# A change to a kernel

A Trainium2 kernel in Tile for eight cores. Each change is traced through the code before it is run; then its result is given, and at the end why.

## The inputs

From the reference program:

~~~python
D_MODEL = 1024
BATCH = 1
SEQ = 512
DEPTH = 1
CHUNK = 64
MEM_LEN = 256
MIX_DIM = D_MODEL
GLA_HEADS = 4
GLA_DV = MIX_DIM // 2 // GLA_HEADS
GLA_DK = GLA_DV // 2
GLA_GATE_RANK = 16
GLA_TAU = 16.0
SB_HEADS = 8
SB_HD = MIX_DIM // 2 // SB_HEADS
SB_BLOCK = 128
MEM_HEADS = 4
MEM_HD = D_MODEL // MEM_HEADS
N_EXPERTS = 32
TOP_K = 4
D_EXPERT = D_MODEL
SWIGLU_LIMIT = 7.0
SWIGLU_ALPHA = 1.702
EXPERT_BLOCK = 128
EPS = 1e-5
Q_G = GLA_HEADS * GLA_DK
V_G = GLA_HEADS * GLA_DV
SB_W = SB_HEADS * SB_HD
IN_SPLITS = (Q_G, Q_G, V_G, GLA_GATE_RANK, V_G, SB_W, SB_W, SB_W)
IN_DIM = sum(IN_SPLITS)
IN_OFFSETS = tuple(int(v) for v in np.cumsum(IN_SPLITS)[:-1])
kernel_name = "hybrid_gla_stickbreak_moe_block"
_drawn_inputs = setup_float32
def setup_float32(seed: int = 0) -> dict:
    key = jax.random.key(0)
    ks = jax.random.split(key, 24)
    def nrm(k, shape, scale):
        return jax.random.normal(k, shape, jnp.float32) * scale
    def gain(k, shape):
        return 1.0 + 0.05 * jax.random.normal(k, shape, jnp.float32)
    L = DEPTH
    return {
        'x': nrm(ks[0], (BATCH, SEQ, D_MODEL), 1.0),
        'mem': nrm(ks[1], (BATCH, MEM_LEN, D_MODEL), 1.0),
        'g_mix': gain(ks[2], (L, D_MODEL)),
        'w_in': nrm(ks[3], (L, D_MODEL, IN_DIM), D_MODEL ** -0.5),
        'w_gla_gate': nrm(ks[4], (L, GLA_GATE_RANK, Q_G), GLA_GATE_RANK ** -0.5),
        'b_gla_gate': nrm(ks[5], (L, Q_G), 0.5),
        'g_gla_head': gain(ks[6], (L, GLA_DV)),
        'w_out': nrm(ks[7], (L, MIX_DIM, D_MODEL), MIX_DIM ** -0.5),
        'g_mem_q': gain(ks[8], (L, D_MODEL)),
        'g_mem_kv': gain(ks[9], (L, D_MODEL)),
        'w_mq': nrm(ks[10], (L, D_MODEL, MEM_HEADS * MEM_HD), D_MODEL ** -0.5),
        'w_mk': nrm(ks[11], (L, D_MODEL, MEM_HEADS * MEM_HD), D_MODEL ** -0.5),
        'w_mv': nrm(ks[12], (L, D_MODEL, MEM_HEADS * MEM_HD), D_MODEL ** -0.5),
        'w_mo': nrm(ks[13], (L, MEM_HEADS * MEM_HD, D_MODEL), (MEM_HEADS * MEM_HD) ** -0.5),
        'g_ffn': gain(ks[14], (L, D_MODEL)),
        'w_router': nrm(ks[15], (L, D_MODEL, N_EXPERTS), D_MODEL ** -0.5),
        'b_router': nrm(ks[16], (L, N_EXPERTS), 0.01),
        'w_gu': nrm(ks[17], (L, N_EXPERTS, D_MODEL, 2 * D_EXPERT), D_MODEL ** -0.5),
        'b_gu': nrm(ks[18], (L, N_EXPERTS, 2 * D_EXPERT), 0.02),
        'w_down': nrm(ks[19], (L, N_EXPERTS, D_EXPERT, D_MODEL), D_EXPERT ** -0.5),
        'b_down': nrm(ks[20], (L, N_EXPERTS, D_MODEL), 0.02),
        'g_final': gain(ks[21], (D_MODEL,)),
    }
def setup_float32(seed=0):
    import zlib
    import numpy as np
    out = dict(_drawn_inputs(seed))
    spreads = {}
    factors = {'b_gu': 5.846, 'b_down': 6.682}
    for name, (base, spread) in spreads.items():
        noise = np.random.default_rng([zlib.crc32(name.encode()), seed]).standard_normal(out[name].shape)
        drawn = base * np.exp(spread * noise) if base else spread * noise
        out[name] = __import__('jax').numpy.asarray(drawn.astype(out[name].dtype))
    for name, factor in factors.items():
        out[name] = (out[name] * factor).astype(out[name].dtype)
    return out
def setup_inputs():
    return {k: jnp.asarray(v).astype(jnp.bfloat16) for k, v in setup_float32(0).items()}
~~~

## The kernel

This version passes the check below. Lines that stand in the diff are not repeated here, as marked.

~~~python
import concourse.bass as bass
import concourse.tile as tile
from concourse import mybir
ACT = mybir.ActivationFunctionType
OP = mybir.AluOpType
AX = mybir.AxisListType
BF = mybir.dt.bfloat16
F32 = mybir.dt.float32
I32 = mybir.dt.int32
GROUPS = [list(range(8))]
CAP = 96
EPS = 1e-5
STAGE = None
# ... lines 14 to 19 stand in the diff
        "b_gu": (None, c, None),
        "w_down": (None, c, None, None),
    }
def kernel(tc, ins, outs):
    nc = tc.nc
    out = outs[0]
# ... lines 26 to 32 stand in the diff
    const = st.enter_context(tc.tile_pool(name="const", bufs=1, side="left"))
    wexp = st.enter_context(tc.tile_pool(name="wexp", bufs=1, side="left"))
    psum = st.enter_context(tc.tile_pool(name="psum", bufs=8, space=bass.MemoryType.PSUM))
    def ps(shape=None, dt=F32):
        t = psum.tile([128, 512] if dt == F32 else [128, 1024], dt, tag="b", name="b")
        return t
    ident = const.tile([128, 128], BF, name="ident")
    G.memset(ident[:], 0.0)
    G.affine_select(out=ident[:], in_=ident[:], pattern=[[-1, 128]], compare_op=OP.not_equal, fill=1.0, base=0, channel_multiplier=1)
    trin = const.tile([128, 128], BF, name="trin")
    G.memset(trin[:], -1.0)
    G.affine_select(out=trin[:], in_=trin[:], pattern=[[-1, 128]], compare_op=OP.is_ge, fill=0.0, base=0, channel_multiplier=1)
    negm = const.tile([128, 128], BF, name="negm")
    G.memset(negm[:], 0.0)
    G.affine_select(out=negm[:], in_=negm[:], pattern=[[1, 128]], compare_op=OP.is_gt, fill=-1e30, base=0, channel_multiplier=-1)
    gt = const.tile([128, 128], BF, name="gt")
    G.memset(gt[:], -1.0 / 16)
    G.affine_select(out=gt[:], in_=gt[:], pattern=[[-1, 128]], compare_op=OP.is_gt, fill=0.0, base=0, channel_multiplier=1)
    G.memset(gt[64:128, 0:64], 0.0)
    ustr = const.tile([128, 128], BF, name="ustr")
    G.memset(ustr[:], 1.0)
    G.affine_select(out=ustr[:], in_=ustr[:], pattern=[[1, 128]], compare_op=OP.is_gt, fill=0.0, base=0, channel_multiplier=-1)
    nones = const.tile([128, 128], BF, name="nones")
    V.memset(nones[:], -1.0)
    ones = const.tile([128, 128], BF, name="ones")
    V.memset(ones[:], 1.0)
    ind = const.tile([128, 2], BF, name="ind")
    V.memset(ind[:], 0.0)
    V.memset(ind[0:64, 0:1], -1.0 / 16)
    V.memset(ind[64:128, 1:2], -1.0 / 16)
    fold = const.tile([128, 128], F32, name="fold")
    G.memset(fold[:], 0.0)
    for b in (0, 64, -64):
        G.affine_select(out=fold[:], in_=fold[:], pattern=[[-1, 128]], compare_op=OP.not_equal, fill=1.0, base=b, channel_multiplier=1)
    selb = const.tile([128, 16], F32, name="selb")
    V.tensor_reduce(out=selb[:], in_=ident[:].rearrange("q (r p) -> q p r", r=8), axis=AX.X, op=OP.add)
    sel = const.tile([128, 4, 64], BF, name="sel")
    V.memset(sel[:], 0.0)
    for j in range(4):
        V.tensor_copy(sel[:, j, j * 16:(j + 1) * 16], selb[:])
    ioti = const.tile([128, CAP], I32, name="ioti")
    G.iota(ioti[:], pattern=[[1, CAP]], base=0, channel_multiplier=0)
    iota = const.tile([128, CAP], BF, name="iota")
    V.tensor_copy(iota[:], ioti[:])
    mhalf = const.tile([128, 1], F32, name="mhalf")
# ... lines 78 to 86 stand in the diff
    bdn = const.tile([32, 1024], BF, name="bdn")
    dense = ExitStack()
    dp = dense.enter_context(tc.tile_pool(name="dense", bufs=1, side="left"))
    mid = ExitStack()
    bp = mid.enter_context(tc.tile_pool(name="mid", bufs=1, side="right"))
    def dtile(shape, dt, name, tag=None):
        return dp.tile(shape, dt, name=name, tag=tag or name)
# ... lines 94 to 167 stand in the diff
    load_expert(0, gu_w[0], dn_w[0])
    def evac_dump(ap, p0, rows, cols):
        nc.sync.dma_start(out=out[0, p0:p0 + rows, 0:cols], in_=ap)
    def close():
# ... lines 172 to 253 stand in the diff
    for c in range(4):
        mm(pd[0:64, 256 + 2 * c:258 + 2 * c], spg[:, c, :], ind[:])
    fdec = dtile([128, 256], F32, "fdec")
    S.activation(out=fdec[:], in_=pd[:, 0:256], func=ACT.Exp)
# ... lines 258 to 291 stand in the diff
    sq = dtile([128, 512], BF, "sq")
# ... lines 293 to 312 stand in the diff
        mm(pk[:, 0:256], wmk[:, k, :], mT[:, k, :], k == 0, k == 7)
    for mt in range(2):
        for k in range(8):
            mm(pk[:, 256 + mt * 128:384 + mt * 128], mT[:, k, mt * 128:(mt + 1) * 128], wmv[:, k, :], k == 0, k == 7)
    S.copy(out=kv[:], in_=pk[:])
    kvR = btile([128, 8, 512], BF, "kvR")
    with tc.collective(replica_groups=GROUPS, shared_outs=[kvR[:]], sems=1) as cc:
        (rs,) = cc.sems
        inc = cc.remote_dma_broadcast_einops(kvR[:], kv[:], remote_sem=rs, repeat="R p f -> S p R f")
        cc.wait_inc(rs, inc, acquire=[kvR[:]])
# ... lines 323 to 336 stand in the diff
        ss = bp.tile([128, 1], F32, tag="ss", name="ss", bufs=4)
        S.activation(out=junk[:], in_=xt[:], func=ACT.Square, accum_out=ss[:])
        pf = ps()
        mm(pf[:, 0:1], fold[:], ss[:])
        r = const.tile([128, 1], F32, name=nm)
        V.tensor_scalar(out=r[:], in0=pf[:, 0:1], scalar1=1.0 / 1024, scalar2=EPS, op0=OP.mult, op1=OP.add)
        G.tensor_tensor(out=r[:], in0=r[:], in1=mhalf[:], op=OP.pow)
        return r
    def transp(src, nm):
        p = ps(dt=BF)
        for c in range(4):
            T.transpose(p[:, c * 128:(c + 1) * 128], src[:, c * 128:(c + 1) * 128], ident[:])
# ... lines 349 to 355 stand in the diff
    h2 = btile([128, 512], BF, "h2")
    V.scalar_tensor_tensor(out=h2[:], in0=x2[:], scalar=r2[:], in1=gmq[:], op0=OP.mult, op1=OP.mult)
    h2T = transp(h2, "h2T")
    pq = ps()
    for jt in range(8):
        for k in range(8):
            mm(pq[:, jt * 64:(jt + 1) * 64], wmq[:, k, jt * 128:(jt + 1) * 128], h2T[:, k % 4, k // 4, :], k == 0, k == 7)
    qmT = btile([128, 8, 64], BF, "qmT")
    S.activation(out=qmT[:], in_=pq[:].rearrange("p (j t) -> p j t", j=8), func=ACT.Copy, scale=1.0 / 16)
    pS = ps()
    for i in range(2):
        for kk in range(2):
            for hp in range(2):
                jt = 2 * (hp * 2 + i) + kk
                mm(pS[hp * 64:(hp + 1) * 64, i * 256:(i + 1) * 256], qmT[:, jt, :], kvR[:, jt, 0:256], kk == 0, kk == 1, skip=True)
    nmx = btile([128, 2], F32, "nmx")
    V.tensor_reduce(out=nmx[:], in_=pS[:].rearrange("p (i m) -> p i m", i=2), axis=AX.X, op=OP.max, negate=True)
    pe = btile([128, 2, 256], BF, "pe")
    ls = btile([128, 2], F32, "ls")
    for i in range(2):
        S.activation(out=pe[:, i, :], in_=pS[:, i * 256:(i + 1) * 256], func=ACT.Exp, bias=nmx[:, i:i + 1], accum_out=ls[:, i:i + 1])
    V.reciprocal(out=ls[:], in_=ls[:])
    pn = btile([128, 2, 256], BF, "pn")
    for i in range(2):
        V.tensor_scalar(out=pn[:, i, :], in0=pe[:, i, :], scalar1=ls[:, i:i + 1], scalar2=None, op0=OP.mult)
    pp = ps(dt=BF)
    for i in range(2):
        for mt in range(2):
            o_ = (i * 2 + mt) * 128
            T.transpose(pp[:, o_:o_ + 128], pn[:, i, mt * 128:(mt + 1) * 128], ident[:])
    pT = btile([128, 4, 128], BF, "pT")
    S.copy(out=pT[:], in_=pp[:, 0:512].rearrange("p (a t) -> p a t", a=4))
    pv = ps()
    for jt in range(8):
        hd_ = jt // 2
        hp, i = hd_ // 2, hd_ % 2
        for mt in range(2):
# ... lines 393 to 399 stand in the diff
        d = btile([128, 512], BF, "dump")
        V.tensor_copy(d[:], x3[:])
        evac_dump(d[:], 0, 128, 512)
        d2 = btile([128, 512], BF, "dump2")
        V.tensor_copy(d2[:], x2[:])
        evac_dump(d2[:], 128, 128, 512)
        late.close()
        mid.close()
        st.close()
        return
    r3 = rstd_of(x3, "r3")
    h3f = btile([128, 512], F32, "h3f")
    V.scalar_tensor_tensor(out=h3f[:], in0=x3[:], scalar=r3[:], in1=gff[:], op0=OP.mult, op1=OP.mult)
    h3 = btile([128, 512], BF, "h3")
    S.copy(out=h3[:], in_=h3f[:])
    with tc.collective(replica_groups=GROUPS, shared_outs=[hall[:]], sems=1) as cc:
        (rs,) = cc.sems
        inc = cc.remote_dma_broadcast_einops(hall[:], h3[:], remote_sem=rs, repeat="R (a p) f -> S (R p) a f", sizes={"a": 8})
        cc.wait_inc(rs, inc, acquire=[hall[:]])
    h3l = btile([128, 512], BF, "h3l")
    V.tensor_tensor(out=h3l[:], in0=h3f[:], in1=h3[:], op=OP.subtract)
    hTh = transp(h3, "hTh")
    hTl = transp(h3l, "hTl")
    pl = ps()
    for k in range(8):
        mm(pl[0:64, 0:32], hTh[:, k % 4, k // 4, :], wr[:, k, :], k == 0, False)
    for k in range(8):
        mm(pl[0:64, 0:32], hTl[:, k % 4, k // 4, :], wr[:, k, :], False, False)
    mm(pl[0:64, 0:32], ones[0:1, 0:64], br[:], False, True)
    lg = btile([64, 32], F32, "lg")
    V.tensor_copy(lg[:], pl[0:64, 0:32])
    top = btile([64, 8], F32, "top")
    V.max(out=top[:], in_=lg[:])
    nt = btile([64, 1], F32, "nt")
    V.tensor_scalar(out=nt[:], in0=top[:, 0:1], scalar1=-1.0, scalar2=None, op0=OP.mult)
    eg = btile([64, 32], F32, "eg")
    S.activation(out=eg[:], in_=lg[:], func=ACT.Exp, bias=nt[:])
    em = btile([64, 32], F32, "em")
    gs = btile([64, 1], F32, "gs")
    V.scalar_tensor_tensor(out=em[:], in0=lg[:], scalar=top[:, 3:4], in1=eg[:], op0=OP.is_ge, op1=OP.mult, accum_out=gs[:])
    V.reciprocal(out=gs[:], in_=gs[:])
    gates = btile([64, 32], F32, "gates")
    V.tensor_scalar(out=gates[:], in0=em[:], scalar1=gs[:], scalar2=None, op0=OP.mult)
    with tc.collective(replica_groups=GROUPS, shared_outs=[gall[:]], sems=1) as cc:
        (rs,) = cc.sems
        inc = cc.remote_dma_broadcast_einops(gall[:], gates[:], remote_sem=rs, rearrange="R (j p) (S e) -> S (R p) j e", sizes={"j": 4, "e": 4})
        cc.wait_inc(rs, inc, acquire=[gall[:]])
    gb = btile([64, 32], BF, "gb")
    V.tensor_copy(gb[:], gates[:])
    pgt = ps(dt=BF)
    T.transpose(pgt[0:32, 0:64], gb[:], ident[0:64, 0:64])
    gbT = btile([32, 64], BF, "gbT")
    V.tensor_copy(gbT[:], pgt[0:32, 0:64])
    pbd = ps()
    for h in range(2):
        mm(pbd[h * 64:(h + 1) * 64, :], gbT[:], bdn[:, h * 512:(h + 1) * 512], True, True, skip=True)
    V.tensor_tensor(out=x3b[:], in0=pbd[:], in1=x3[:], op=OP.add)
    mid.close()
    lp = late.enter_context(tc.tile_pool(name="late2", bufs=1, side="right", reuse_waits="tile"))
    gu_w[2] = lp.tile([128, 8, 2048], BF, name="gu2")
    dn_w[2] = lp.tile([128, 8, 1024], BF, name="dn2")
    load_expert(2, gu_w[2], dn_w[2])
    S.preload_act_table_set("exp_and_others")
    msk = lp1.tile([128, 4, 4], BF, name="msk")
    V.tensor_scalar(out=msk[:], in0=gall[:], scalar1=0.0, scalar2=None, op0=OP.is_gt)
    thou = lp1.tile([1, 16], BF, name="thou")
    V.memset(thou[:], 1024.0)
    pp_ = ps()
    pos = pp_[:, 0:16].rearrange("p (j e) -> p j e", j=4)
    mm(pp_[:, 0:16], ones[0:1, :], thou[:], True, True)
    mm(pp_[:, 0:16], ustr[:], msk[:].rearrange("p j e -> p (j e)"), False, True, skip=True)
    for j in range(3):
        for j2 in range(j + 1, 4):
            mm(pos[:, j2, :], ones[:], msk[:, j, :], False, True, skip=True)
    posm = lp1.tile([128, 4, 4], F32, name="posm")
    V.scalar_tensor_tensor(out=posm[:], in0=msk[:], scalar=-1024.0, in1=pos, op0=OP.mult, op1=OP.add)
    P = lp.tile([128, 4, 4, CAP], BF, name="P")
    Pw = lp.tile([128, 4, 4, CAP], BF, name="Pw")
# ... lines 478 to 486 stand in the diff
            dn_w[3] = wexp.tile([128, 8, 1024], BF, tag="dn", name="dn")
            load_expert(3, gu_w[3], dn_w[3])
        gu, dn = gu_w[e], dn_w[e]
        hT = lp1.tile([128, 8, CAP], BF, tag="hT", name="hT", bufs=2)
        for q in range(2):
            pH = ps()
            for c in range(4):
                for j in range(4):
                    mm(pH[:, c * CAP:(c + 1) * CAP], hall[:, q * 4 + j, c * 128:(c + 1) * 128], P[:, e, j, :], j == 0, j == 3)
            S.copy(out=hT[:, q * 4:(q + 1) * 4, :], in_=pH[:, 0:4 * CAP].rearrange("p (c s) -> p c s", c=4))
        for j in range(4):
            V.tensor_scalar(out=Pw[:, e, j, :], in0=iota[:], scalar1=posm[:, j, e:e + 1], scalar2=gall[:, j, e:e + 1], op0=OP.is_equal, op1=OP.mult)
        actT = lp1.tile([128, 8, CAP], BF, tag="actT", name="actT", bufs=2)
        for q in range(2):
            gc = lp1.tile([128, 4, CAP], F32, tag="gc", name="gc", bufs=1)
            lc = lp1.tile([128, 4, CAP], F32, tag="lc", name="lc", bufs=1)
            for part_ in range(2):
                pG = ps()
                for c in range(4):
                    ft = part_ * 8 + q * 4 + c
                    for k in range(8):
                        mm(pG[:, c * CAP:(c + 1) * CAP], gu[:, k, ft * 128:(ft + 1) * 128], hT[:, k, :], k == 0, k == 7)
                for c in range(4):
                    ft = part_ * 8 + q * 4 + c
                    b = (bgT if part_ == 0 else bgl)[:, e * 16 + ft:e * 16 + ft + 1]
                    V.tensor_scalar(out=(gc if part_ == 0 else lc)[:, c, :], in0=pG[:, c * CAP:(c + 1) * CAP], scalar1=b, scalar2=7.0 + part_, op0=OP.add, op1=OP.min)
            tn = lp1.tile([128, 4, CAP], F32, tag="tn", name="tn", bufs=1)
            S.activation(out=tn[:], in_=gc[:], func=ACT.Tanh, scale=0.851)
            V.scalar_tensor_tensor(out=lc[:], in0=lc[:], scalar=-6.0, in1=gc[:], op0=OP.max, op1=OP.mult)
            V.tensor_scalar(out=tn[:], in0=tn[:], scalar1=1.0, scalar2=0.5, op0=OP.add, op1=OP.mult)
            V.tensor_tensor(out=actT[:, q * 4:(q + 1) * 4, :], in0=tn[:], in1=lc[:], op=OP.mult)
        for h in range(2):
            pY = ps()
            for f in range(8):
                mm(pY[0:CAP, :], actT[:, f, :], dn[:, f, h * 512:(h + 1) * 512], f == 0, f == 7)
            S.copy(out=y[:, e, h * 512:(h + 1) * 512], in_=pY[0:CAP, :])
        pPT = ps(dt=BF)
        for j in range(4):
            T.transpose(pPT[0:CAP, j * 128:(j + 1) * 128], Pw[:, e, j, :], ident[:])
        S.copy(out=PT[:, e, :], in_=pPT[0:CAP, 0:512])
    for j in range(4):
        for h in range(2):
            pc = ps()
            for e in range(4):
                mm(pc[:], PT[:, e, j * 128:(j + 1) * 128], y[:, e, h * 512:(h + 1) * 512], e == 0, e == 3)
            if h == 0:
# ... lines 533 to 539 stand in the diff
            inc = cc.remote_dma_broadcast_einops(recv[:, j, :], part[:, j, :], remote_sem=cc.sems[j], rearrange="R (S p) f -> S (R p) f")
        for j in range(4):
            cc.wait_inc(cc.sems[j], inc, acquire=[recv[:, j, :]])
    pR = ps()
    for j in range(4):
        for h in range(2):
            mm(pR[h * 64:(h + 1) * 64, :], sel[:, j, :], recv[:, j, h * 512:(h + 1) * 512], j == 0, j == 3, skip=True)
    x4 = lp.tile([128, 512], F32, name="x4")
    V.tensor_tensor(out=x4[:], in0=pR[:], in1=x3b[:], op=OP.add)
    jk = lp.tile([128, 512], BF, name="jk")
    ss4 = lp.tile([128, 1], F32, name="ss4")
    S.activation(out=jk[:], in_=x4[:], func=ACT.Square, accum_out=ss4[:])
    pf = ps()
    mm(pf[:, 0:1], fold[:], ss4[:])
    r4 = lp.tile([128, 1], F32, name="r4")
    V.tensor_scalar(out=r4[:], in0=pf[:, 0:1], scalar1=1.0 / 1024, scalar2=EPS, op0=OP.mult, op1=OP.add)
# ... lines 556 to 562 stand in the diff
        cc.wait_inc(rs, inc, acquire=[fin[:]])
    ov = out[0].rearrange("(r t) (h f) -> h t r f", t=64, h=2)
    nc.sync.dma_start(out=ov[0], in_=fin[0:64, :, :])
    nc.scalar.dma_start(out=ov[1], in_=fin[64:128, :, :])
    late.close()
    st.close()
~~~

## The check

Each version is built for the chip and then run in the instruction-level simulator with its race detector on. The run must end, and the outputs must be finite and agree with the reference within bounds. A version can fail by a data race, a semaphore race, a deadlock, NaN or inf, wrong values, a read of memory that it has not written, or a refusal by the build. The simulator fills memory that was never written with NaN and refuses most reads of bytes that still belong to an earlier tile. Tile gives a tile its slot at its first write; tiles of one tag take their slots in the order in which the code first writes them, while other ready work may be reordered; a deadlock over slots is found when the kernel is built.

## Change 1, to the kernel above

~~~diff
--- before.py
+++ after.py
@@ -14,6 +14,7 @@
 def input_shard_spec():
     c = ("core_a", "core_b", "hbm")
     return {
+        "w_in": (None, c, None),
         "w_mk": (None, None, c),
         "w_mv": (None, None, c),
         "w_gu": (None, c, None, None),
@@ -26,7 +27,6 @@
     V, S, G, T = nc.vector, nc.scalar, nc.gpsimd, nc.tensor
     def mm(o, l, r, start=True, stop=True, skip=False):
         return T.matmul(o, l, r, start=start, stop=stop, skip_group_check=skip)
-    pid = nc.sync.partition_id()
     from contextlib import ExitStack
     st = ExitStack()
     st.enter_context(tc.manual_schedule(engines={mybir.EngineType.Activation}))
@@ -78,9 +78,7 @@
     V.memset(mhalf[:], -0.5)
     epst = const.tile([128, 1], F32, name="epst")
     V.memset(epst[:], EPS)
-    x3b = const.tile([128, 512], F32, name="x3b")
     gfin = const.tile([128, 512], BF, name="gfin")
-    hall = const.tile([128, 8, 512], BF, tag="hall", name="hall")
     gall = const.tile([128, 4, 4], F32, name="gall")
     bgT = const.tile([128, 64], F32, name="bgT")
     bgl = const.tile([128, 64], F32, name="bgl")
@@ -94,74 +92,74 @@
     def btile(shape, dt, name, tag=None):
         return bp.tile(shape, dt, name=name, tag=tag or name)
     X = ins["x"][0]
-    W = ins["w_in"][0]
-    x_sb = dtile([128, 4, 1024], BF, "x_sb", "x8")
-    gmix = dtile([128, 1024], BF, "gmix", "gmix")
-    S.dma_start(out=gmix[:], in_=ins["g_mix"][0].partition_broadcast(128))
+    oc = None
+    bulk = []
+    def load(o, i):
+        d = nc.sync.dma_start(out=o, in_=i)
+        if len(bulk) >= 4:
+            tc.add_manual_dep(d.ins, bulk[-4].ins.name, mybir.DependencyInfo(mybir.DependencyClass.Sync, mybir.DependencyReason.DATA), reason="bulk")
+        bulk.append(d)
+        return d
+    ident_f = dtile([128, 128], F32, "ident_f")
+    V.tensor_copy(ident_f[:], ident[:])
+    st1 = btile([128, 8192], BF, "st1", "wmq")
+    st2 = btile([128, 8192], BF, "st2", "wout")
+    w_raw = st1[:, 0:3088]
+    x_sb = st1[:, 4096:8192].rearrange("p (c d) -> p c d", c=4)
+    stA = st2[:, 0:2048].rearrange("p (s c) -> p s c", s=8)
+    stB = st2[:, 2048:4608].rearrange("p (s c) -> p s c", s=8)
+    g8 = dtile([8, 128], BF, "g8")
+    wgate = dtile([16, 256], BF, "wgate")
+    nc.sync.dma_start(out=w_raw[:, 1552:3088], in_=ins["w_in"][0][:, 1552:3088])
+    S.dma_start(out=w_raw[:, 0:1552], in_=ins["w_in"][0][:, 0:1552])
     for c in range(4):
         nc.sync.dma_start(out=x_sb[:, c, :], in_=X[c * 128:(c + 1) * 128, :])
-    wA = dtile([128, 8, 128], BF, "wA")
-    wB = dtile([128, 8, 128], BF, "wB")
-    wC = dtile([128, 8, 320], BF, "wC")
-    wglr = dtile([128, 8, 16], BF, "wglr")
-    wgate = dtile([16, 64], BF, "wgate")
-    bgate = dtile([1, 64], BF, "bgate")
-    hd = (pid // 2) * 64
+    S.dma_start(out=g8[:], in_=ins["g_mix"][0].rearrange("(k p) -> k p", p=128))
+    S.dma_start(out=wgate[:], in_=ins["w_gla_gate"][0])
+    S.preload_act_table_set("softplus")
+    pid = nc.sync.partition_id()
     oc = pid * 64
-    other = (pid + 1 - (pid % 2) * 2) * 64
-    def wcols(base, n=64):
-        return W[:, bass.ds(base, n)].rearrange("(k p) c -> p k c", p=128)
-    S.dma_start(out=wglr[:], in_=W[:, 1024:1040].rearrange("(k p) c -> p k c", p=128))
-    nc.sync.dma_start(out=wA[:, :, 0:64], in_=wcols(oc + 1552))
-    nc.sync.dma_start(out=wA[:, :, 64:128], in_=wcols(oc + 2064))
-    nc.sync.dma_start(out=wgate[:], in_=ins["w_gla_gate"][0][:, bass.ds(hd, 64)])
-    nc.sync.dma_start(out=bgate[:], in_=ins["b_gla_gate"][0:1, bass.ds(hd, 64)])
-    nc.sync.dma_start(out=wC[:, :, 0:64], in_=wcols(oc + 2576))
-    nc.sync.dma_start(out=wC[:, :, 64:128], in_=wcols(hd + 256))
-    nc.sync.dma_start(out=wC[:, :, 128:192], in_=wcols(oc + 512))
-    nc.sync.dma_start(out=wC[:, :, 192:256], in_=wcols(other + 512))
-    nc.sync.dma_start(out=wB[:, :, 0:64], in_=wcols(oc + 1040))
-    nc.sync.dma_start(out=wB[:, :, 64:128], in_=wcols(hd))
+    bgate = dtile([128, 64], BF, "bgate")
+    nc.sync.dma_start(out=bgate[:], in_=ins["b_gla_gate"][0][bass.ds((pid // 2) * 64, 64)].partition_broadcast(128))
     ghead = dtile([64, 1], BF, "ghead")
     nc.sync.dma_start(out=ghead[:], in_=ins["g_gla_head"][0][bass.ds((pid % 2) * 64, 64)].unsqueeze(1))
-    mem_sb = dtile([128, 2, 1024], BF, "mem_sb", "m4")
+    mem_sb = dtile([128, 2, 1024], BF, "mem_sb")
     gkv = dtile([128, 1024], BF, "gkv")
-    S.dma_start(out=mem_sb[:], in_=ins["mem"][0].rearrange("(c p) d -> p c d", p=128))
-    S.dma_start(out=gkv[:], in_=ins["g_mem_kv"][0].partition_broadcast(128))
+    load(mem_sb[:], ins["mem"][0].rearrange("(c p) d -> p c d", p=128))
+    load(gkv[:], ins["g_mem_kv"][0].partition_broadcast(128))
     wmk = dtile([128, 8, 128], BF, "wmk")
     wmv = dtile([128, 8, 128], BF, "wmv")
-    nc.sync.dma_start(out=wmk[:], in_=ins["w_mk"][0].rearrange("(k p) c -> p k c", p=128))
-    nc.sync.dma_start(out=wmv[:], in_=ins["w_mv"][0].rearrange("(k p) c -> p k c", p=128))
-    wout = btile([128, 8, 1024], BF, "wout")
-    wo = ins["w_out"][0]
-    nc.sync.dma_start(out=wout[0:64, :, :], in_=wo[0:512, :].rearrange("(r p) n -> p r n", p=64))
-    nc.sync.dma_start(out=wout[64:128, :, :], in_=wo[512:1024, :].rearrange("(r p) n -> p r n", p=64))
+    load(wmk[:], ins["w_mk"][0].rearrange("(p k) c -> p k c", k=8))
+    load(wmv[:], ins["w_mv"][0].rearrange("(p k) c -> p k c", k=8))
     xres = btile([128, 512], BF, "xres")
     for h in range(2):
         nc.sync.dma_start(out=xres[h * 64:(h + 1) * 64, :], in_=X[bass.ds(oc, 64), h * 512:(h + 1) * 512])
     gmq = btile([128, 512], BF, "gmq")
     gff = btile([128, 512], BF, "gff")
-    for t_, nm in ((gmq, "g_mem_q"), (gff, "g_ffn")):
+    for t_, gs_ in ((gmq, ins["g_mem_q"][0]), (gff, ins["g_ffn"][0]), (gfin, ins["g_final"])):
         for h in range(2):
-            nc.sync.dma_start(out=t_[h * 64:(h + 1) * 64, :], in_=ins[nm][0][h * 512:(h + 1) * 512].partition_broadcast(64))
-    for h in range(2):
-        nc.sync.dma_start(out=gfin[h * 64:(h + 1) * 64, :], in_=ins["g_final"][h * 512:(h + 1) * 512].partition_broadcast(64))
-    wmq = btile([128, 8, 1024], BF, "wmq")
-    nc.sync.dma_start(out=wmq[:], in_=ins["w_mq"][0].rearrange("(k p) n -> p k n", p=128))
-    wmo = btile([128, 8, 1024], BF, "wmo")
-    nc.sync.dma_start(out=wmo[:], in_=ins["w_mo"][0].rearrange("(k p) n -> p k n", p=128))
+            load(t_[h * 64:(h + 1) * 64, :], gs_[h * 512:(h + 1) * 512].partition_broadcast(64))
     wr = btile([128, 8, 32], BF, "wr")
-    nc.sync.dma_start(out=wr[:], in_=ins["w_router"][0].rearrange("(k p) e -> p k e", p=128))
+    load(wr[:], ins["w_router"][0].rearrange("(k p) e -> p k e", p=128))
     br = btile([1, 32], BF, "br")
-    nc.sync.dma_start(out=br[:], in_=ins["b_router"][0:1, :])
+    load(br[:], ins["b_router"][0:1, :])
     bgu_r = dtile([64, 128], BF, "bgu_r")
-    nc.sync.dma_start(out=bgu_r[:], in_=ins["b_gu"][0].rearrange("e (f p) -> (e f) p", p=128))
-    nc.sync.dma_start(out=bdn[:], in_=ins["b_down"][0])
+    load(bgu_r[:], ins["b_gu"][0].rearrange("e (f p) -> (e f) p", p=128))
+    load(bdn[:], ins["b_down"][0])
+    wout = btile([128, 8, 1024], BF, "wout", "wout")
+    wo = ins["w_out"][0]
+    for q in range(2):
+        for h in range(2):
+            load(wout[h * 64:(h + 1) * 64, 4 * q:4 * q + 4, :], wo[h * 512 + q * 256:h * 512 + (q + 1) * 256, :].rearrange("(r p) n -> p r n", p=64))
+    wmq = btile([128, 8, 1024], BF, "wmq", "wmq")
+    def load_rows(t_, src):
+        for q in range(4):
+            load(t_[:, 2 * q:2 * q + 2, :], src[q * 256:(q + 1) * 256, :].rearrange("(k p) n -> p k n", p=128))
+    load_rows(wmq, ins["w_mq"][0])
     def load_expert(e, gu_t, dn_t):
-        for q in range(4):
-            nc.sync.dma_start(out=gu_t[:, 2 * q:2 * q + 2, :], in_=ins["w_gu"][0, e][q * 256:(q + 1) * 256, :].rearrange("(k p) n -> p k n", p=128))
-        for q in range(2):
-            nc.sync.dma_start(out=dn_t[:, 4 * q:4 * q + 4, :], in_=ins["w_down"][0, e][q * 512:(q + 1) * 512, :].rearrange("(k p) n -> p k n", p=128))
+        for q in range(8):
+            load(gu_t[:, q, :], ins["w_gu"][0, e][q * 128:(q + 1) * 128, :])
+        load_rows(dn_t, ins["w_down"][0, e])
     gu_w, dn_w = {}, {}
     gu_w[0] = wexp.tile([128, 8, 2048], BF, tag="gu", name="gu")
     dn_w[0] = wexp.tile([128, 8, 1024], BF, tag="dn", name="dn")
@@ -172,82 +170,111 @@
         dense.close()
         mid.close()
         st.close()
-    xnT = dtile([128, 8, 512], BF, "xnT")
+    pg = ps(dt=BF)
+    T.transpose(pg[0:16, 0:128], w_raw[:, 1024:1040], ident[:])
+    wglT = dtile([16, 128], BF, "wglT")
+    V.tensor_copy(wglT[:], pg[0:16, 0:128])
+    pw = ps()
+    mm(pw[:, 0:256], wglT[:], wgate[:])
+    V.tensor_copy(stA[:, :, 0:192].rearrange("p s (a c) -> p a s c", a=3), w_raw[:, 1552:3088].rearrange("p (a s c) -> p a s c", a=3, s=8))
+    for d in range(2):
+        V.tensor_copy(stA[:, d::2, 192:256], w_raw[:, 256:512].rearrange("p (s c) -> p s c", s=4))
+    S.copy(out=stB[:, :, 0:64], in_=w_raw[:, 512:1024].rearrange("p (s c) -> p s c", s=8))
+    vgx = w_raw[:, 512:1024].rearrange("p (s d c) -> p s d c", d=2, c=64)
+    for d in range(2):
+        V.tensor_copy(stB[:, d::2, 64:128], vgx[:, :, 1 - d, :])
+        S.copy(out=stB[:, d::2, 256:320], in_=w_raw[:, 0:256].rearrange("p (s c) -> p s c", s=4))
+        V.tensor_copy(stB[:, d::2, 128:192], pw[:, 0:256].rearrange("p (s c) -> p s c", s=4))
+    S.copy(out=stB[:, :, 192:256], in_=w_raw[:, 1040:1552].rearrange("p (s c) -> p s c", s=8))
+    wA = dtile([128, 8, 256], BF, "wA")
+    wB = dtile([128, 8, 320], BF, "wB")
+    with tc.collective(replica_groups=GROUPS, shared_outs=[wA[:], wB[:]], sems=2) as cc:
+        inc = cc.remote_dma_broadcast_einops(wA[:], stA, remote_sem=cc.sems[0], rearrange="R p S c -> S p R c")
+        inc2 = cc.remote_dma_broadcast_einops(wB[:], stB, remote_sem=cc.sems[1], rearrange="R p S c -> S p R c")
+        cc.wait_inc(cc.sems[0], inc, acquire=[wA[:]])
+        cc.wait_inc(cc.sems[1], inc2, acquire=[wB[:]])
+    pgm = ps(dt=BF)
+    T.transpose(pgm[:, 0:8], g8[:], ident[0:8, 0:8])
+    gm = dtile([128, 8], F32, "gm")
+    V.tensor_copy(gm[:], pgm[:, 0:8])
+    gm1 = dtile([128, 8], F32, "gm1")
+    V.tensor_scalar(out=gm1[:], in0=pgm[:, 0:8], scalar1=-1.0, scalar2=None, op0=OP.add)
+    xT = dtile([128, 8, 512], BF, "xT")
+    ss = dtile([128, 4], F32, "ssx")
+    rx = dtile([128, 4], F32, "rx")
+    prb = ps()
     for c in range(4):
-        junk = dp.tile([128, 1024], BF, tag="junk", name="junk", bufs=1)
-        ss = dp.tile([128, 1], F32, tag="ss", name="ss", bufs=4)
-        S.activation(out=junk[:], in_=x_sb[:, c, :], func=ACT.Square, accum_out=ss[:])
-        r = dp.tile([128, 1], F32, tag="r", name="r", bufs=4)
-        V.tensor_scalar(out=r[:], in0=ss[:], scalar1=1.0 / 1024, scalar2=EPS, op0=OP.mult, op1=OP.add)
-        G.tensor_tensor(out=r[:], in0=r[:], in1=mhalf[:], op=OP.pow)
-        xn = dp.tile([128, 1024], BF, tag="xn", name="xn", bufs=2)
-        V.scalar_tensor_tensor(out=xn[:], in0=x_sb[:, c, :], scalar=r[:], in1=gmix[:], op0=OP.mult, op1=OP.mult)
         pt = ps(dt=BF)
         for k in range(8):
-            T.transpose(pt[:, k * 128:(k + 1) * 128], xn[:, k * 128:(k + 1) * 128], ident[:])
-        S.copy(out=xnT[:, :, c * 128:(c + 1) * 128], in_=pt[:].rearrange("p (k t) -> p k t", k=8))
-    mT = dtile([128, 8, 256], BF, "mT")
-    for c in range(2):
+            T.transpose(pt[:, k * 128:(k + 1) * 128], x_sb[:, c, k * 128:(k + 1) * 128], ident[:])
+        S.copy(out=xT[:, :, c * 128:(c + 1) * 128], in_=pt[:].rearrange("p (k t) -> p k t", k=8))
         junk = dp.tile([128, 1024], BF, tag="junk", name="junk", bufs=1)
-        ss = dp.tile([128, 1], F32, tag="ss", name="ss", bufs=4)
-        S.activation(out=junk[:], in_=mem_sb[:, c, :], func=ACT.Square, accum_out=ss[:])
-        r = dp.tile([128, 1], F32, tag="r", name="r", bufs=4)
-        V.tensor_scalar(out=r[:], in0=ss[:], scalar1=1.0 / 1024, scalar2=EPS, op0=OP.mult, op1=OP.add)
-        G.tensor_tensor(out=r[:], in0=r[:], in1=mhalf[:], op=OP.pow)
-        xn = dp.tile([128, 1024], BF, tag="xn", name="xn", bufs=2)
-        V.scalar_tensor_tensor(out=xn[:], in0=mem_sb[:, c, :], scalar=r[:], in1=gkv[:], op0=OP.mult, op1=OP.mult)
-        pt = ps(dt=BF)
-        for k in range(8):
-            T.transpose(pt[:, k * 128:(k + 1) * 128], xn[:, k * 128:(k + 1) * 128], ident[:])
-        S.copy(out=mT[:, :, c * 128:(c + 1) * 128], in_=pt[:].rearrange("p (k t) -> p k t", k=8))
-    pg = ps(dt=BF)
+        S.activation(out=junk[:], in_=x_sb[:, c, :], func=ACT.Square, accum_out=ss[:, c:c + 1])
+    xg = dtile([128, 8, 512], BF, "xg", "xg")
+    xd = dtile([128, 8, 512], BF, "xd", "xd")
     for k in range(8):
-        T.transpose(pg[0:16, k * 128:(k + 1) * 128], wglr[:, k, :], ident[:])
-    wglT = dtile([16, 1024], BF, "wglT")
-    V.tensor_copy(wglT[:], pg[0:16, :])
-    pw = ps()
+        V.tensor_scalar(out=xg[:, k, :], in0=xT[:, k, :], scalar1=gm[:, k:k + 1], scalar2=None, op0=OP.mult)
+    V.tensor_scalar(out=rx[:], in0=ss[:], scalar1=1.0 / 1024, scalar2=EPS, op0=OP.mult, op1=OP.add)
+    G.tensor_tensor(out=rx[:], in0=rx[:], in1=mhalf[:].to_broadcast([128, 4]), op=OP.pow)
     for k in range(8):
-        mm(pw[:, k * 64:(k + 1) * 64], wglT[:, k * 128:(k + 1) * 128], wgate[:])
-    V.tensor_copy(wC[:, :, 256:320], pw[:].rearrange("p (k c) -> p k c", k=8))
+        V.tensor_scalar(out=xd[:, k, :], in0=xT[:, k, :], scalar1=gm1[:, k:k + 1], scalar2=None, op0=OP.mult)
+    for c in range(4):
+        mm(prb[:, c * 128:(c + 1) * 128], rx[:, c:c + 1].to_broadcast([128, 128]), ident_f[:])
+    rbc = dtile([128, 512], F32, "rbc")
+    S.copy(out=rbc[:], in_=prb[:])
     gh2 = dtile([64, 1], F32, "gh2")
     V.tensor_scalar(out=gh2[:], in0=ghead[:], scalar1=1.0, scalar2=None, op0=OP.mult)
-    pb = ps(dt=BF)
-    T.transpose(pb[:, 0:64], bgu_r[:], ident[0:64, 0:64])
-    V.tensor_copy(bgT[:], pb[:, 0:64])
-    V.tensor_scalar(out=bgl[:], in0=pb[:, 0:64], scalar1=1.0, scalar2=None, op0=OP.add)
     pA = ps()
     for k in range(8):
-        mm(pA[:], wA[:, k, :], xnT[:, k, :], k == 0, k == 7)
+        mm(pA[:], wA[:, k, 0:128], xg[:, k, :], k == 0, k == 7)
     qsT = dtile([64, 512], BF, "qsT")
     ksT = dtile([64, 512], BF, "ksT")
-    S.activation(out=qsT[:], in_=pA[0:64, :], func=ACT.Copy, scale=0.125)
-    V.tensor_copy(ksT[:], pA[64:128, :])
-    vkv = dtile([128, 4, 256], BF, "vkv")
-    spg = dtile([128, 4, 64], BF, "spg")
-    for c in range(4):
+    V.scalar_tensor_tensor(out=qsT[:], in0=pA[0:64, :], scalar=0.125, in1=rbc[0:64, :], op0=OP.mult, op1=OP.mult)
+    V.tensor_tensor(out=ksT[:], in0=pA[64:128, :], in1=rbc[64:128, :], op=OP.mult)
+    vv = dtile([128, 4, 192], BF, "vv")
+    kgf = dtile([128, 4, 64], F32, "kgf")
+    glg = dtile([128, 4, 64], F32, "glg")
+    def proj_c(c):
         pC = ps()
+        first = True
+        for xx in (xT, xd):
+            for k in range(8):
+                l = xx[:, k, c * 128:(c + 1) * 128]
+                mm(pC[:, 0:128], l, wA[:, k, 128:256], first, True, skip=not first)
+                first = False
+                mm(pC[:, 128:256], l, wB[:, k, 0:128], False, True, skip=True)
         for k in range(8):
-            mm(pC[:, 0:320], xnT[:, k, c * 128:(c + 1) * 128], wC[:, k, :], k == 0, k == 7)
-        mm(pC[:, 256:320], ones[0:1, :], bgate[:], False, True, skip=True)
-        S.activation(out=spg[:, c, :], in_=pC[:, 256:320], func=ACT.Softplus, scale=-1.0)
-        V.tensor_copy(vkv[:, c, :], pC[:, 0:256])
+            mm(pC[:, 256:320], xg[:, k, c * 128:(c + 1) * 128], wB[:, k, 128:192], False, True, skip=True)
+        V.scalar_tensor_tensor(out=glg[:, c, :], in0=pC[:, 256:320], scalar=rx[:, c:c + 1], in1=bgate[:], op0=OP.mult, op1=OP.add)
+        V.tensor_scalar(out=kgf[:, c, :], in0=pC[:, 64:128], scalar1=rx[:, c:c + 1], scalar2=None, op0=OP.mult)
+        V.tensor_scalar(out=vv[:, c, 64:192], in0=pC[:, 128:256], scalar1=rx[:, c:c + 1], scalar2=None, op0=OP.mult)
+        V.tensor_scalar(out=vv[:, c, 0:64], in0=pC[:, 0:64], scalar1=rx[:, c:c + 1], scalar2=None, op0=OP.mult)
+    proj_c(0)
     zt = []
-    spAT = dtile([128, 2, 4, 512], BF, "spAT", "x8")
-    sp = spAT[:, 0]
+    sph = dtile([128, 2, 4, 512], BF, "sph")
     for i in range(4):
         z = ps()
         zt.append(z)
         mm(z[:, i * 128:512], ksT[:, i * 128:(i + 1) * 128], qsT[:, i * 128:512], True, True)
         mm(z[:, i * 128:(i + 1) * 128], ident[:], negm[:], False, True, skip=True)
-        S.activation(out=sp[:, i, i * 128:512], in_=z[:, i * 128:512], func=ACT.Softplus)
+        spf = dp.tile([128, 512], F32, tag="spf", name="spf", bufs=2)
+        S.activation(out=spf[:, i * 128:512], in_=z[:, i * 128:512], func=ACT.Softplus)
+        V.tensor_copy(sph[:, 0, i, i * 128:512], spf[:, i * 128:512])
+        V.tensor_tensor(out=sph[:, 1, i, i * 128:512], in0=spf[:, i * 128:512], in1=sph[:, 0, i, i * 128:512], op=OP.subtract)
+    for c in range(1, 4):
+        proj_c(c)
+    spg = dtile([128, 4, 64], BF, "spg")
+    S.activation(out=spg[:], in_=glg[:], func=ACT.Softplus, scale=-1.0)
     pB = ps()
-    for k in range(8):
-        mm(pB[:], wB[:, k, :], xnT[:, k, :], k == 0, k == 7)
+    for xx in (xT, xd):
+        for k in range(8):
+            mm(pB[:], wB[:, k, 192:320], xx[:, k, :], k == 0 and xx is xT, k == 7 and xx is xd)
+    rgs = dtile([64, 512], F32, "rgs")
+    V.tensor_tensor(out=rgs[:], in0=pB[0:64, :], in1=rbc[0:64, :], op=OP.mult)
     qgT = dtile([64, 512], BF, "qgT")
-    V.tensor_scalar(out=qgT[:], in0=pB[64:128, :], scalar1=0.125, scalar2=None, op0=OP.mult)
-    for i in range(3, -1, -1):
-        for j in range(i, 4):
-            mm(zt[i][:, j * 128:512], trin[:] if j == i else nones[:], sp[:, j, j * 128:512], False, True, skip=True)
+    V.scalar_tensor_tensor(out=qgT[:], in0=pB[64:128, :], scalar=0.125, in1=rbc[64:128, :], op0=OP.mult, op1=OP.mult)
+    spr = dtile([64, 512], F32, "spr")
+    S.activation(out=spr[:], in_=rgs[:], func=ACT.Softplus, scale=-1.0)
     S.preload_act_table_set("natural_log_exp_and_others")
     pd = ps()
     mm(pd[:, 0:256], gt[:], spg[:].rearrange("p c d -> p (c d)"))
@@ -258,34 +285,31 @@
     dec = dtile([64, 8], F32, "dec")
     S.activation(out=dec[:], in_=pd[0:64, 256:264], func=ACT.Exp)
     kdec = dtile([128, 4, 64], BF, "kdec")
-    V.tensor_tensor(out=kdec[:], in0=vkv[:, :, 64:128], in1=fdec[:].rearrange("p (c d) -> p c d", c=4), op=OP.mult)
-    AT = spAT[:, 1]
-    for i in range(4):
+    V.tensor_tensor(out=kdec[:], in0=kgf[:], in1=fdec[:].rearrange("p (c d) -> p c d", c=4), op=OP.mult)
+    for i in range(3, -1, -1):
+        for j in range(i, 4):
+            for hl in range(2):
+                mm(zt[i][:, j * 128:512], trin[:] if j == i else nones[:], sph[:, hl, j, j * 128:512], False, True, skip=True)
+    AT = dtile([128, 4, 512], BF, "AT", "xg")
+    for i in (3, 2, 1, 0):
         S.activation(out=AT[:, i, i * 128:512], in_=zt[i][:, i * 128:512], func=ACT.Exp)
-    oT = dtile([128, 512], BF, "oT")
-    po = ps()
-    for i in range(4):
-        mm(po[64:128, i * 128:512], vkv[:, i, 0:64], AT[:, i, i * 128:512], i == 0, True, skip=True)
-    V.tensor_copy(oT[64:128, :], po[64:128, :])
-    th = dp.tile([64, 512], F32, name="th", tag="xn", bufs=2)
-    S.activation(out=th[:], in_=pB[0:64, :], func=ACT.Exp, scale=-1.0)
-    V.tensor_scalar(out=th[:], in0=th[:], scalar1=1.0, scalar2=None, op0=OP.add)
-    V.reciprocal(out=th[:], in_=th[:])
-    sg = dp.tile([64, 512], F32, name="sg", tag="xn", bufs=2)
-    V.tensor_tensor(out=sg[:], in0=th[:], in1=pB[0:64, :], op=OP.mult)
+    oh = dtile([128, 8, 2, 64], BF, "oh")
     pU = [ps(), ps()]
     for n in range(8):
         c, b = n // 2, (n % 2) * 64
-        mm(pU[n % 2][0:64, c * 128:(c + 1) * 128], kdec[b:b + 64, c, :], vkv[b:b + 64, c, 128:256])
-    stf = dtile([64, 8, 128], F32, "stf", "m4")
-    stb = dtile([64, 8, 128], BF, "stb", "junk")
+        mm(pU[n % 2][0:64, c * 128:(c + 1) * 128], kdec[b:b + 64, c, :], vv[b:b + 64, c, 64:192])
+    stf = dtile([64, 8, 128], F32, "stf", "wA")
+    stb = dtile([64, 8, 128], BF, "stb")
     for n in range(8):
         u = pU[n % 2][0:64, (n // 2) * 128:(n // 2 + 1) * 128]
         if n == 0:
             V.tensor_copy(stf[:, 0, :], u)
         else:
             V.scalar_tensor_tensor(out=stf[:, n, :], in0=stf[:, n - 1, :], scalar=dec[:, n:n + 1], in1=u, op0=OP.mult, op1=OP.add)
-        G.tensor_copy(out=stb[:, n, :], in_=stf[:, n, :])
+        S.copy(out=stb[:, n, :], in_=stf[:, n, :])
+    po = ps()
+    for n_, i in enumerate((0, 3, 2, 1)):
+        mm(po[64:128, i * 128:512], vv[:, i, 0:64], AT[:, i, i * 128:512], n_ == 0, True, skip=True)
     pog = ps()
     for n in range(8):
         mm(pog[:, n * 64:(n + 1) * 64], stb[:, n, :], qgT[:, n * 64:(n + 1) * 64])
@@ -293,20 +317,46 @@
     S.activation(out=sq[:], in_=pog[:], func=ACT.Square)
     pss = ps()
     mm(pss[0:64, :], ones[:, 0:64], sq[:])
-    rg = dtile([64, 512], F32, "rg", "gmix")
+    V.tensor_tensor(out=rgs[:], in0=pog[0:64, :], in1=rgs[:], op=OP.mult)
+    rg = dp.tile([64, 512], F32, tag="spf", name="rg", bufs=2)
     S.activation(out=rg[:], in_=pss[0:64, :], func=ACT.Ln, scale=1.0 / 128, bias=epst[0:64, :])
-    S.activation(out=rg[:], in_=rg[:], func=ACT.Exp, scale=-0.5)
-    V.tensor_tensor(out=rg[:], in0=rg[:], in1=pog[0:64, :], op=OP.mult)
-    V.scalar_tensor_tensor(out=oT[0:64, :], in0=rg[:], scalar=gh2[:], in1=sg[:], op0=OP.mult, op1=OP.mult)
+    V.scalar_tensor_tensor(out=rg[:], in0=rg[:], scalar=0.5, in1=spr[:], op0=OP.mult, op1=OP.add)
+    S.activation(out=rg[:], in_=rg[:], func=ACT.Exp, scale=-1.0)
+    of = dtile([128, 512], F32, "of")
+    S.copy(out=of[64:128, :], in_=po[64:128, :])
+    V.scalar_tensor_tensor(out=of[0:64, :], in0=rgs[:], scalar=gh2[:], in1=rg[:], op0=OP.mult, op1=OP.mult)
+    ofv = of[:].rearrange("p (s t) -> p s t", s=8)
+    V.tensor_copy(oh[:, :, 0, :], ofv)
+    V.tensor_tensor(out=oh[:, :, 1, :], in0=ofv, in1=oh[:, :, 0, :], op=OP.subtract)
     if STAGE == "oT":
-        evac_dump(oT[:], 0, 128, 512)
+        od = dtile([128, 512], BF, "od")
+        V.tensor_copy(od[:], of[:])
+        evac_dump(od[:], 0, 128, 512)
         close()
         return
-    oR = btile([128, 8, 64], BF, "oR")
+    oR = btile([128, 8, 128], BF, "oR")
     with tc.collective(replica_groups=GROUPS, shared_outs=[oR[:]], sems=1) as cc:
         (rs,) = cc.sems
-        inc = cc.remote_dma_broadcast_einops(oR[:], oT[:].rearrange("p (s t) -> p s t", s=8), remote_sem=rs, rearrange="R p S t -> S p R t")
+        inc = cc.remote_dma_broadcast_einops(oR[:], oh[:].rearrange("p s a t -> p s (a t)"), remote_sem=rs, rearrange="R p S t -> S p R t")
         cc.wait_inc(rs, inc, acquire=[oR[:]])
+    mT = dtile([128, 8, 256], BF, "mT", "xd")
+    for c in range(2):
+        junk = dp.tile([128, 1024], BF, tag="junk", name="junk", bufs=1)
+        ss = dp.tile([128, 1], F32, tag="ss", name="ss", bufs=2)
+        S.activation(out=junk[:], in_=mem_sb[:, c, :], func=ACT.Square, accum_out=ss[:])
+        r = dp.tile([128, 1], F32, tag="r", name="r", bufs=2)
+        V.tensor_scalar(out=r[:], in0=ss[:], scalar1=1.0 / 1024, scalar2=EPS, op0=OP.mult, op1=OP.add)
+        G.tensor_tensor(out=r[:], in0=r[:], in1=mhalf[:], op=OP.pow)
+        xn = dp.tile([128, 1024], BF, tag="xn", name="xn", bufs=2)
+        V.scalar_tensor_tensor(out=xn[:], in0=mem_sb[:, c, :], scalar=r[:], in1=gkv[:], op0=OP.mult, op1=OP.mult)
+        pt = ps(dt=BF)
+        for k in range(8):
+            T.transpose(pt[:, k * 128:(k + 1) * 128], xn[:, k::8], ident[:])
+        S.copy(out=mT[:, :, c * 128:(c + 1) * 128], in_=pt[:].rearrange("p (k t) -> p k t", k=8))
+    pb = ps(dt=BF)
+    T.transpose(pb[:, 0:64], bgu_r[:], ident[0:64, 0:64])
+    V.tensor_copy(bgT[:], pb[:, 0:64])
+    V.tensor_scalar(out=bgl[:], in0=pb[:, 0:64], scalar1=1.0, scalar2=None, op0=OP.add)
     kv = dtile([128, 512], BF, "kv")
     pk = ps()
     for k in range(8):
@@ -323,14 +373,18 @@
     dense.close()
     late = ExitStack()
     lp1 = late.enter_context(tc.tile_pool(name="late1", bufs=1, side="left", reuse_waits="tile"))
+    wmo = lp1.tile([128, 8, 1024], BF, tag="wmo", name="wmo")
+    load_rows(wmo, ins["w_mo"][0])
+    hall = lp1.tile([128, 8, 512], BF, tag="hall", name="hall")
+    x3b = lp1.tile([128, 512], F32, name="x3b")
     gu_w[1] = lp1.tile([128, 8, 2048], BF, name="gu1")
     dn_w[1] = lp1.tile([128, 8, 1024], BF, name="dn1")
     load_expert(1, gu_w[1], dn_w[1])
-    def colproj(lhs, w):
+    def colproj(lhss, w):
         p = ps()
-        for r_ in range(8):
+        for n_, (r_, l) in enumerate(lhss):
             for h in range(2):
-                mm(p[h * 64:(h + 1) * 64, :], lhs(r_), w[:, r_, h * 512:(h + 1) * 512], r_ == 0, r_ == 7, skip=True)
+                mm(p[h * 64:(h + 1) * 64, :], l, w[:, r_, h * 512:(h + 1) * 512], n_ == 0, n_ == len(lhss) - 1, skip=True)
         return p
     def rstd_of(xt, nm):
         junk = bp.tile([128, 512], BF, tag="jk5", name="jk5", bufs=2)
@@ -349,7 +403,7 @@
         t = btile([128, 4, 2, 64], BF, nm)
         S.copy(out=t[:], in_=p[:, 0:512].rearrange("p (c h t) -> p c h t", c=4, h=2))
         return t
-    pX = colproj(lambda r_: oR[:, r_, :], wout)
+    pX = colproj([(r_, oR[:, r_, a_ * 64:(a_ + 1) * 64]) for a_ in range(2) for r_ in range(8)], wout)
     x2 = btile([128, 512], F32, "x2")
     V.tensor_tensor(out=x2[:], in0=pX[:], in1=xres[:], op=OP.add)
     r2 = rstd_of(x2, "r2")
@@ -393,7 +447,7 @@
             mm(pv[:, jt * 64:(jt + 1) * 64], kvR[:, jt, 256 + mt * 128:384 + mt * 128], pT[:, i * 2 + mt, hp * 64:(hp + 1) * 64], mt == 0, mt == 1)
     omT = btile([128, 8, 64], BF, "omT")
     S.copy(out=omT[:], in_=pv[:].rearrange("p (j t) -> p j t", j=8))
-    pO = colproj(lambda r_: omT[:, r_, :], wmo)
+    pO = colproj([(r_, omT[:, r_, :]) for r_ in range(8)], wmo)
     x3 = btile([128, 512], F32, "x3")
     V.tensor_tensor(out=x3[:], in0=pO[:], in1=x2[:], op=OP.add)
     if STAGE == "x3":
@@ -478,9 +532,10 @@
     for e in range(4):
         for j in range(4):
             V.tensor_scalar(out=P[:, e, j, :], in0=iota[:], scalar1=posm[:, j, e:e + 1], scalar2=None, op0=OP.is_equal)
-    y = lp.tile([CAP, 4, 1024], BF, name="y")
+    yp = lp1.tile([128, 2, 4, 1024], BF, tag="wmo", name="yp")
+    y = yp[0:CAP, 0]
+    part = yp[:, 1]
     PT = lp.tile([CAP, 4, 512], BF, name="PT")
-    part = lp.tile([128, 4, 1024], BF, tag="pf", name="part")
     for e in range(4):
         if e == 3:
             gu_w[3] = wexp.tile([128, 8, 2048], BF, tag="gu", name="gu")
@@ -533,7 +588,7 @@
                 S.copy(out=part[:, j, 0:512], in_=pc[:])
             else:
                 V.tensor_copy(part[:, j, 512:1024], pc[:])
-    recv_t = const.tile([128, 8, 512], BF, tag="hall", name="recv")
+    recv_t = lp1.tile([128, 8, 512], BF, tag="hall", name="recv")
     recv = recv_t[:].rearrange("p (j h) f -> p j (h f)", j=4)
     with tc.collective(replica_groups=GROUPS, shared_outs=[recv_t[:]], sems=4) as cc:
         for j in range(4):
@@ -556,7 +611,7 @@
     G.tensor_tensor(out=r4[:], in0=r4[:], in1=mhalf[:], op=OP.pow)
     yo = lp.tile([128, 512], BF, name="yo")
     V.scalar_tensor_tensor(out=yo[:], in0=x4[:], scalar=r4[:], in1=gfin[:], op0=OP.mult, op1=OP.mult)
-    fin = lp.tile([128, 8, 512], BF, tag="pf", name="fin")
+    fin = lp1.tile([128, 8, 512], BF, tag="wmo", name="fin")
     with tc.collective(replica_groups=GROUPS, shared_outs=[fin[:]], sems=1) as cc:
         (rs,) = cc.sems
         inc = cc.remote_dma_broadcast_einops(fin[:], yo[:], remote_sem=rs, repeat="R p f -> S p R f")
~~~

### Trace

1. Hunks in order.
 - Shard spec: `w_in` split on dim 1, 128 rows per core. `pid` moves later.
 - const: `x3b` and `hall` leave the pool.
 - Loads: `st1` (tag "wmq") holds `w_raw` and `x_sb`. `st2` (tag "wout") holds `stA` and `stB`. `load` chains each bulk DMA to the one four before. `wmk`/`wmv` use the row order `(p k)`. `wmo` leaves mid.
 - Projections: a new two-semaphore collective fills `wA` and `wB`. RMS scaling moves after the matmuls (`rx`, `rbc`). New `xT`, `xg`, `xd`, `sph`, `vv`, `kgf`, `glg`, `rgs`, `spr`.
 - Attention and GLA: hi/lo `sph`, `AT` on tag "xg", `stf` on tag "wA", `po` moved after `pU`, `oh`/`oR` carry hi and lo.
 - Memory branch moves later, with `mT` on tag "xd".
 - Late: `wmo`, `hall`, `x3b` in `lp1`. `yp` and `fin` share tag "wmo", `recv` shares "hall". `colproj` takes a list.

2. Weight columns. The splits give q 0, k 256, v 512, gate 1024, output gate 1040, SB q/k/v 1552/2064/2576, end 3088, which is `w_raw`'s width. `stA` slot s: columns 0:192 hold q, k, v of SB head s; 192:256 hold `w_raw[:, 256:512]` of GLA head s//2, because `d::2` with four heads gives slots 0,2,4,6 then 1,3,5,7. Slot 5 gets k-head 2, as the old `(pid // 2) * 64` gave core 5. `stB` slot s: 0:64 own v half, 64:128 the other half through `vgx[:, :, 1 - d, :]`, 128:192 the folded gate, 192:256 output gate, 256:320 q. All 256 and 320 columns of every slot are written before the broadcast. Sizes: 8*256 = 2048 and 8*320 = 2560, ending at 4608, inside 8192.

3. Broadcast. `"R p S c -> S p R c"` puts, on core S, sender R's 128 rows at `wA[:, R, :]`. With row shards in rank order, R is the k index, the same k as `xT[:, k, :]`. The two transfers use `cc.sems[0]` and `cc.sems[1]`, each with its own wait and `acquire`, so neither increment can meet the other wait.

4. Folded gate. `pg[0:16, 0:128]` is the transpose of [128,16]. `wglT` [16,128] against `wgate` [16,256] gives `pw[:, 0:256]`, heads 0..3 in 64 columns. `bgate` is now a 128-partition broadcast added after `rx`, which gives rstd*(x·W)+b as required.

5. Scaling. `g8` [8,128] transposes to `gm[p, k] = g[k*128+p]`. `xg` = x*g; `xT + xd` = x + x*(g-1), the same product split in two. For `prb`, the stationary operand is `rx` repeated over 128 columns and the moving one is `ident_f`, so out[m,n] = rx[n]. Both are fp32. Four groups share the bank in disjoint columns, each a single matmul, so a later start does not harm earlier finished data. `ident_f` is written by VectorE and `rx` by VectorE and GpSimd before use.

6. `pC` bits. First matmul: columns 0:128 with start, which clears the bank. Second: 128:256 without start, bits clear, so it overwrites. Its k=1 trip adds. After sixteen trips the gate columns 256:320 start with clear bits, so the k=0 write overwrites and k=7 finishes. The Trainium skill's PSUM page states exactly this for a first_mm issued only once in a bank. `vv`, `kgf` and `glg` take 0:64, 128:256, 64:128 and 256:320 in agreement with steps 2 and 3.

7. `pB`: `wB[:, k, 192:320]` is output gate then q, so `pB[0:64]` feeds `rgs` and `pB[64:128]` feeds `qgT`. Start occurs once, at k=0 with `xT`. Operands: each VectorE instruction here has one PSUM input, and its SBUF partner starts at the same partition (`rbc[64:128]` beside `pA[64:128]`). No pair of SBUF inputs starts in different quadrants.

8. Stick-breaking. `spf` has two slots for four trips; VectorE reads both uses of trip 0 before trip 2 can take its slot. Parts read equal parts written: `[i*128:512]`. The zt loop reads `sph[:, hl, j, j*128:512]` for j ≥ i, all written. `AT` is filled 3,2,1,0. `po` goes 0,3,2,1: trip 0 starts over all 512 columns, then trip 3 adds to 384:512, trip 1 to 128:512. No unwritten column is accumulated.

9. Can PSUM slots deadlock, ACT being manual? Four z tiles stay held to the `AT` exponentials. `pC` tiles drain by VectorE alone; `pB` drains to `rgs`/`qgT`; `pd` is fourth+two at worst. ACT order is `spg`, `spr`, `fdec`, `dec`, then `AT`; none of the earlier ones needs a z release, given allocation from free slots. `pU` takes two more: at most 4+1+1+2 = 8, and `pB` and `pd` are released without the z tiles. `po`'s first write follows `AT[:, 0]`; the z tiles are then free. The `stb` ACT copies need `pU` and VectorE only. It closes.

10. Output gate. Before: silu(r)*rsqrt(ms). Now exp(-(0.5 ln(ms) + softplus(-r))) equals rsqrt(ms)*sigmoid(r), times `rgs`*`pog`*`gh2`. `spr` is read from `rgs` before the in-place multiply. The functions after the preload are Exp, Ln, Square and Copy.

11. Reused tags. `stf` [64,8,128] fp32 is 4096 bytes, as `wA` is; `wA`'s last readers are the `pC` matmuls of c=3, upstream of `kdec` and so of `stf`. `AT` (4096) waits for `xg`'s gate reads, also upstream. `mT` waits for `xd`'s `pB` reads. `wmq` follows `w_raw` and `x_sb`; `wout` follows the `stA`/`stB` sends. Could that SP wait close a cycle? The loads that feed `w_raw`, `x_sb`, `mem_sb`, `wmk` and `xres` all stand earlier, and the `load` chain points only backward.

12. Memory branch. `wmk` row is p*8+k; `xn[:, k::8]` transposed puts feature p*8+k on partition p. They agree, and `wmv` likewise.

13. `oR`: each 128-column slot is hi 64 then lo 64; `colproj` runs 16 lhs entries, start at 0, stop at 15. `wout[h*64:, 4q+r]` comes from row h*512+q*256+r*64+p, the old mapping.

14. Space, in bytes with 32-byte rounding. const: 7264. wexp: 49152. dense: `xT`, `xg`, `xd`, `sph` 32768; `wA`+`wB` 9216; `mem_sb`, `gkv`, `wmk`, `wmv` 10240; `spf`, `xn` 8192; `junk`, `rbc`, `rgs`, `spr`, `oh`, `stb`, `of` 14336; `qsT`, `ksT`, `qgT`, `kgf`, `glg`, `fdec`, `sq`, `kv` 8192; `vv` 1536; `spg`, `kdec`, `ident_f`, `wgate` 2048; the rest about 1248; total 87776. mid: two staging tags 32768, `kvR` 8192, others to 67104. Sum 211296, against about 208 KiB: about 1,500 spare. The late phase: left 56416 + `lp1` 86656, beside mid 67104, is 210176; beside late2 63552 it is 206624. It fits, narrowly.

15. Late tags. `yp` is 2*4*1024*2 = 16384, equal to `wmo`, whose readers are the `pO` matmuls. `fin` waits for `part`'s sends, as both did under "pf". `y` reads 96 partitions, all written per e. `recv` follows `hall`'s last `pH` reads. `x3b` is written before `x4` and `lp1` stays open to the end.

16. Weighing. No fault was found. The riskiest new access is the remote fill of `wA`/`wB` feeding the `pC` groups; separate semaphores with `acquire=[wA[:]]` and `acquire=[wB[:]]` close it. The residual doubt is the margin of about 1,500 bytes, which rests on the approximate 208 KiB figure, and builder behaviour in slot choice. The forecast is a pass.

Verdict before the run: it passes the check (chance of passing: 79 in 100).

### Result

The version deadlocked.

~~~text
concourse.bass_interp.DeadlockException: Deadlock detected!
Tile st2_174 (needed by I-251, InstTensorCopy from kernel.py::182) is waiting for a slot of tag 'wout' of pool 'mid' (bufs=1); all of that tag's slots are held by wout_218.
Tile wmq_223 (needed by I-224, InstDMACopy from kernel.py::98) is waiting for a slot of tag 'wmq' (without tag= or offset=, a tile's tag is its name) of pool 'mid' (bufs=1); all of that tag's slots are held by st1_173.
If the tiles on a line above must be live at the same time, raise bufs= for their tag or give some of them another tag.
Core 0, ins I-230, InstDMACopy from kernel.py::98 deadlocked waiting for instruction I-224, InstDMACopy from kernel.py::98 to complete in instruction I-230
Core 0, ins I-231, InstDMACopy from kernel.py::98 deadlocked waiting for instruction I-225, InstDMACopy from kernel.py::98 to complete in instruction I-231
Core 0, ins I-239, InstDMACopy from kernel.py::98 deadlocked waiting for instruction I-235, InstDMACopy from kernels/ti
~~~

## Trying a fix

`st2` lacks a slot because `wout_218` already holds the only slot of tag 'wout'. Slots go by first write. The first write of `st2` is the VectorE copy into `stA`, but the `wout` loads stand above it in the code, so `wout` came first. It frees the slot only after `pX`, which needs `oR`, hence `wA` and `wB`, hence `st2`: a cycle. Step 11 assumed the opposite order. `wmq_223` waits behind `st1_173`, whose readers include the stalled copies into `stA`; I-230 waits for I-224 through the `load` chain. The message is cut after I-239. The early `wout` loads, under the new shared tag, set it off. A repair must write each staging tile first. Issuing both weight loads below all staging reads gives that order without an artificial write; `wmq`, rightly ordered by first write, moves along.

~~~diff
--- before.py
+++ after.py
@@ -147,14 +147,7 @@
     load(bgu_r[:], ins["b_gu"][0].rearrange("e (f p) -> (e f) p", p=128))
     load(bdn[:], ins["b_down"][0])
-    wout = btile([128, 8, 1024], BF, "wout", "wout")
-    wo = ins["w_out"][0]
-    for q in range(2):
-        for h in range(2):
-            load(wout[h * 64:(h + 1) * 64, 4 * q:4 * q + 4, :], wo[h * 512 + q * 256:h * 512 + (q + 1) * 256, :].rearrange("(r p) n -> p r n", p=64))
-    wmq = btile([128, 8, 1024], BF, "wmq", "wmq")
     def load_rows(t_, src):
         for q in range(4):
             load(t_[:, 2 * q:2 * q + 2, :], src[q * 256:(q + 1) * 256, :].rearrange("(k p) n -> p k n", p=128))
-    load_rows(wmq, ins["w_mq"][0])
     def load_expert(e, gu_t, dn_t):
         for q in range(8):
@@ -211,4 +204,11 @@
         junk = dp.tile([128, 1024], BF, tag="junk", name="junk", bufs=1)
         S.activation(out=junk[:], in_=x_sb[:, c, :], func=ACT.Square, accum_out=ss[:, c:c + 1])
+    wout = btile([128, 8, 1024], BF, "wout", "wout")
+    wo = ins["w_out"][0]
+    for q in range(2):
+        for h in range(2):
+            load(wout[h * 64:(h + 1) * 64, 4 * q:4 * q + 4, :], wo[h * 512 + q * 256:h * 512 + (q + 1) * 256, :].rearrange("(r p) n -> p r n", p=64))
+    wmq = btile([128, 8, 1024], BF, "wmq", "wmq")
+    load_rows(wmq, ins["w_mq"][0])
     xg = dtile([128, 8, 512], BF, "xg", "xg")
     xd = dtile([128, 8, 512], BF, "xd", "xd")
~~~

`st2` now takes its slot before `wout`, and `st1` before `wmq`; no staging read or send needs a later bulk load. The chain still points backward, now with expert 0 ahead of both weights, and expert 0 has its own pool. Tags and sizes stay, so the space total does not change. The remaining risk is a fault hidden so far: the PSUM slots around the four z tiles, or a numeric bound. Neither shows in the code, so a pass is likely. Chance of passing: 77 in 100.

The patched version passed the check.

The pass confirms that the first-write order of `st2` and `wout` was the deadlock, and the patch cures it for the check; the patched version was not run on a chip. Moving `wmq` as well was not tested alone. The patch gives up queueing these loads ahead of expert 0. "A repair must write each staging tile first" is too strong: a tag of its own for `wout` also breaks the cycle, but its 16384 bytes exceed step 14's spare of about 1,500.

## Why change 1 failed

The deciding rule is the check's own: a tile takes its slot at its first write, and tiles of one tag are first written in code order. The order of the `btile` calls therefore gives `st2` no claim on the shared slot.

Before the change `wout` and `wmq` each stood alone under its own tag, and no staging tile existed. Their early loads could then make no other tile wait for a slot.

On a chip. The build stops while the instructions are being ordered, so no program exists and nothing reaches a chip.

The trace in hindsight. Step 11 went wrong: "`wout` follows the `stA`/`stB` sends." It did not locate first writes: `load(wout[h * 64:(h + 1) * 64, ...` stands above `V.tensor_copy(stA[:, :, 0:192]...`. The same sentence is right for `wmq`, whose predecessor `st1` is written early by the `w_raw` DMAs.

Its cycle test then asked whether the loads feeding `w_raw` and the others stood earlier and whether the `load` chain pointed backward. Both are true, yet neither examines the edge from `st2` to the slot held by `wout`.

Step 9 looked for slot deadlock among PSUM tiles alone. Step 14's sum recounts to 211296 bytes, and the patched version declares the same tiles. Step 16's doubt named the space margin and slot choice in general, though slot order was given by a stated rule.

To carry over. When two tiles must take turns in one slot of a tag, compare the positions of their first writes, not their `tile()` calls. Then check whether any use of the tile that is written first depends, directly or through other instructions, on the tile that has to wait; if one does, the slot is never freed.
